# A change to a kernel

A Trainium2 kernel in raw Bass. Each change is traced through the code before it is run; then its result is given, and at the end why.

## The inputs

From the reference program:

~~~python
D_MODEL = 1024
BATCH = 1
SEQ = 1024
DEPTH = 1
N_META = 16
CHUNK = 128
HGRN_HEADS = 4
HGRN_HEAD_DIM = 128
HGRN_WIDTH = HGRN_HEADS * HGRN_HEAD_DIM
CONV_GROUPS = 4
CONV_WIDTH_CH = 512
CONV_K = 3
MIX_WIDTH = HGRN_WIDTH + CONV_WIDTH_CH
IN_PROJ_WIDTH = 4 * HGRN_WIDTH + 3 * CONV_WIDTH_CH
N_EXPERTS = 64
TOP_K = 8
EXPERT_FF = 256
SHARED_FF = 256
ROUTED_SCALE = 2.5
EXPERT_BLOCK = 128
EPS = 1e-6
kernel_name = 'hymba_hgrn2_shortconv_moe'
_drawn_inputs = setup_inputs
def setup_inputs(seed: int = 0) -> dict:
    key = jax.random.key(seed)
    ks = jax.random.split(key, 20)
    nrm = jax.random.normal
    return {
        'x': nrm(ks[0], (BATCH, SEQ, D_MODEL), jnp.float32),
        'meta_tokens': nrm(ks[1], (N_META, D_MODEL), jnp.float32),
        'norm_mix_g': 1.0 + 0.02 * nrm(ks[2], (DEPTH, D_MODEL), jnp.float32),
        'w_in': nrm(ks[3], (DEPTH, D_MODEL, IN_PROJ_WIDTH), jnp.float32) * D_MODEL ** -0.5,
        'lb_table': 0.5 * nrm(ks[4], (DEPTH + 1, HGRN_WIDTH), jnp.float32),
        'hgrn_norm_g': 1.0 + 0.02 * nrm(ks[5], (DEPTH, HGRN_WIDTH), jnp.float32),
        'conv_w': nrm(ks[6], (DEPTH, CONV_K, CONV_WIDTH_CH), jnp.float32) * CONV_K ** -0.5,
        'conv_norm_g': 1.0 + 0.02 * nrm(ks[7], (DEPTH, CONV_WIDTH_CH), jnp.float32),
        'w_out': nrm(ks[8], (DEPTH, MIX_WIDTH, D_MODEL), jnp.float32) * MIX_WIDTH ** -0.5,
        'norm_ffn_g': 1.0 + 0.02 * nrm(ks[9], (DEPTH, D_MODEL), jnp.float32),
        'w_router': nrm(ks[10], (DEPTH, D_MODEL, N_EXPERTS), jnp.float32) * D_MODEL ** -0.5,
        'router_bias': 0.01 * nrm(ks[11], (DEPTH, N_EXPERTS), jnp.float32),
        'w_gate_e': nrm(ks[12], (DEPTH, N_EXPERTS, D_MODEL, EXPERT_FF), jnp.float32) * D_MODEL ** -0.5,
        'w_up_e': nrm(ks[13], (DEPTH, N_EXPERTS, D_MODEL, EXPERT_FF), jnp.float32) * D_MODEL ** -0.5,
        'w_down_e': nrm(ks[14], (DEPTH, N_EXPERTS, EXPERT_FF, D_MODEL), jnp.float32) * EXPERT_FF ** -0.5,
        'w_gate_s': nrm(ks[15], (DEPTH, D_MODEL, SHARED_FF), jnp.float32) * D_MODEL ** -0.5,
        'w_up_s': nrm(ks[16], (DEPTH, D_MODEL, SHARED_FF), jnp.float32) * D_MODEL ** -0.5,
        'w_down_s': nrm(ks[17], (DEPTH, SHARED_FF, D_MODEL), jnp.float32) * SHARED_FF ** -0.5,
        'norm_final_g': 1.0 + 0.02 * nrm(ks[18], (D_MODEL,), jnp.float32),
    }
def setup_inputs(seed=0):
    import zlib
    import numpy as np
    out = dict(_drawn_inputs(seed))
    spreads = {}
    factors = {}
    for name, (base, spread) in spreads.items():
        noise = np.random.default_rng([zlib.crc32(name.encode()), seed]).standard_normal(out[name].shape)
        drawn = base * np.exp(spread * noise) if base else spread * noise
        out[name] = __import__('jax').numpy.asarray(drawn.astype(out[name].dtype))
    for name, factor in factors.items():
        out[name] = (out[name] * factor).astype(out[name].dtype)
    return out
~~~

## The kernel

This version passes the check below. Parts that the changes do not touch are left out, as marked.

~~~python
import concourse.bass as bass
from concourse import mybir
from contextlib import ExitStack
F32 = mybir.dt.float32
F32R = mybir.dt.float32r
I32 = mybir.dt.int32
ALU = mybir.AluOpType
ACT = mybir.ActivationFunctionType
P = 128
D = 1024
KT = D // P
T = 1024
TT = T // P
META = 16
ALL = META + T
HEADS = 4
HW = HEADS * P
E_N = 64
# ... lines 19 to 22 left out
CAP = 160
CAP1 = CAP - P
QUARTERS = P // CAP1
DQ = D // QUARTERS
ITEMS = E_N + (T * TOPK) // CAP + 3
PAIRS = ITEMS // 2
MORE = -(-T // CAP) - 1
CHUNKS = MORE + 1
TABLE_ROWS = E_N * CHUNKS + 1
# ... lines 32 to 34 left out
class Chain:
    def __init__(self, engine, sem):
        self.engine, self.sem, self.base, self.k = engine, sem, 0, 0
    def __call__(self, ins):
        ins.then_inc(self.sem, 1)
# ... lines 40 to 43 left out
        self.steps, self.base, self.k = steps, i * steps + self.start, 0
    def leave(self, turns):
        assert self.k == self.steps, (self.k, self.steps)
        self.base, self.k = self.start + turns * self.steps, 0
def bcast(ap, n):
    return ap.rearrange("p (a o) -> p a o", o=1).to_broadcast([ap.shape[0], ap.shape[1], n])
def shared(nc, tensors):
    with ExitStack() as ctx:
        return [ctx.enter_context(nc.sbuf_tensor(name, shape, F32R)) for name, shape in tensors]
def setup(nc, ctx, ins, K):
    def sb(name, shape, dt=F32):
        return ctx.enter_context(nc.sbuf_tensor(name, shape, dt))
    K.ident = sb("ident", [P, P])
    K.ones = sb("ones", [P, P])
    K.tab = sb("tables", [P, 4 * ITEMS + PAIRS])
    K.idx = [K.tab[:, k * ITEMS:(k + 1) * ITEMS].bitcast(I32) for k in range(2)]
    K.gate = [K.tab[:, (2 + k) * ITEMS:(3 + k) * ITEMS] for k in range(2)]
    K.rest = K.tab[:, 4 * ITEMS:4 * ITEMS + PAIRS].bitcast(I32)
    K.expert = sb("expert", [1, ITEMS], I32)
    K.pairs = sb("pairs", [1, 1], I32)
    K.eps = sb("eps", [P, 1])
    (K.WF,) = shared(nc, (("wf_parts", [P, 4, D]),))
    K.wi = sb("wi", [P, KT, HW])
    slots = K.wi[:, :, :].rearrange("p t n -> p (t n)")
    K.slot = [slots[:, i * D:i * D + D] for i in range(4)]
    (K.WQ,) = shared(nc, (("wq_parts", [P, 6, D]),))
    K.place = sb("place", [P, 2 * 3 * KT * FF])
# ... lines 71 to 77 stand in the diff
        return ctx_out.enter_context(nc.sbuf_tensor(name, shape, dt))
    (WI0,) = shared(nc, (("wi_high", [P, KT, HW]),))
    K.G = keep("G", [P, HEADS, T])
    (WI1,) = shared(nc, (("wi_low", [P, KT, HW]),))
    K.QO = keep("QO", [P, HEADS, T])
    K.V = K.place[:, 0:HEADS * ALL].rearrange("p (c t) -> p c t", t=ALL)
    K.ng = keep("ng", [P, 2, HEADS])
    with ExitStack() as ctx:
        def sb(name, shape, dt=F32):
            return ctx.enter_context(nc.sbuf_tensor(name, shape, dt))
        def ps(name, shape):
            return ctx.enter_context(nc.psum_tensor(name, shape, F32))
        sem = lambda n: ctx.enter_context(nc.semaphore(n))
        VT = sb("VT", [P, TT, HW])
        VM = K.tab[0:META, 0:HW]
        FP = K.G[:, :, :].rearrange("p h t -> p (h t)").rearrange("p (c h t) -> p c h t", c=TT, h=HEADS)
        FM = sb("FM", [P, HEADS, META])
        xt = K.place[:, 0:(TT + 1) * D].rearrange("p (j n) -> p j n", n=D)
        junk = K.place[:, (TT + 1) * D:(TT + 2) * D]
        xs = [K.place[:, (TT + 2 + i) * D:(TT + 3 + i) * D] for i in range(2)]
        (XP,) = shared(nc, (("xn_parts", [P, 2, D]),))
        XN = sb("xn", [P, 2, D])
        xn = [XN[:, i, :].rearrange("p (t n) -> p t n", t=KT) for i in range(2)]
        XM = sb("xm_parts", [P, 2, KT, META], F32R)
# ... lines 102 to 120 left out
        B = K.place[:, (HEADS + 1) * ALL:(HEADS + 1) * ALL + T]
        names = ("Z", "EZ", "SG", "KK", "BB", "QS", "QE", "DK", "KE", "KTS", "VC", "ST", "SCT")
        used = (HEADS + 1) * ALL + T
# ... lines 124 to 134 left out
        LF = Z
        DD, WW = ([spare[:, 2 * D + HW * (2 * k + i):2 * D + HW * (2 * k + i + 1)].rearrange("p (h t) -> p h t", h=HEADS)
                   for i in range(2)] for k in range(2))
        blast = sb("blast", [P, HEADS])
        oml, lb = lbw[:, 3, :], lbw[:, 2, :]
        bank = [ps(f"bank{i}", [P, 512]) for i in range(2)]
        bankm = ps("bankm", [P, 512])
        sc = [ps(f"sc{i}", [P, HEADS * P]) for i in range(2)]
        kt_ps, o_ps, st_ps = ps("kt_ps", [P, HEADS, P]), ps("o_ps", [P, HEADS, P]), ps("st_ps", [P, HEADS, P])
        pt = [s[:, :].rearrange("p (a n) -> p a n", a=4) for s in sc] + [kt_ps, o_ps]
        s_x = [sem(f"x_in{j}") for j in range(4)]
        s_m, s_wi = sem("meta_and_gmix_in"), sem("wi_in")
        s_c0, s_c = sem("consts_cleared"), sem("consts_set")
        s_ss, s_rt, s_rs = sem("squares_summed"), sem("root"), sem("rstd_ready")
        s_xs, s_tr = sem("x_scaled"), sem("x_transposed")
        s_ev, s_hi, s_lo = sem("xT_stored"), sem("xT_high"), sem("xT_low")
        s_w = [sem(f"w_in{i}") for i in range(4)]
        s_mm, s_out = sem("projected"), sem("projection_stored")
        s_cst0, s_cst = sem("masks_cleared"), sem("masks_set")
        s_d, s_t = sem("dve_steps"), sem("turns")
        s_vec, s_conv = sem("vectors_in"), sem("conv_steps")
        s_lbx, s_lbe = sem("lb_shifted"), sem("lb_exp")
        s_wsh, s_wsl = sem("w_high"), sem("w_low")
        s_pw, s_ph, s_pl = [sem(f"late_w_in{i}") for i in range(2)], sem("late_w_high"), sem("late_w_low")
# ... lines 159 to 164 stand in the diff
        s_kq = sem("kq_ready")
        s_o, s_oev, s_st, s_stk = sem("o_ready"), sem("o_stored"), sem("state_term"), sem("state_kept")
        block = ctx.enter_context(nc.Block())
        order = [TT] + list(range(TT))
        L1, L2 = HEADS, TT
        V_GROUPS = TT + 1
        NI = KT // 2
        FQ = V_GROUPS + 5 * L1
        LATE = 4 * HEADS
        CONV = 22
        WI_AT = 2
        def rows_of(c):
            return META if order[c] == TT else P
        @block.sync
        def _(sp):
            def load_x(j):
                if j >= 4:
                    sp.wait_ge(s_x[j - 4], 16)
                sp.dma_start(xt[:, j, :], x[:, j, :]).then_inc(s_x[j % 4], 16)
            sp.dma_start(xt[0:META, TT, :], ins["meta_tokens"]).then_inc(s_m, 16)
            sp.dma_start(gmix[:, :], ins["norm_mix_g"].rearrange("l (p t) -> p (l t)", t=KT)).then_inc(s_m, 16)
            load_x(0)
            load_x(1)
            sp.dma_start(K.wi[:, :, :], w_in[:, :, COL_I:COL_I + HW]).then_inc(s_wi, 16)
            for j in range(2, TT):
                load_x(j)
            for s, col in ((0, COL_F), (1, COL_Q)):
                sp.dma_start(wbuf[s], w_in[:, :, col:col + P]).then_inc(s_w[s], 16)
            sp.dma_start(cw[:, :, :].rearrange("p k h -> p (k h)"), ins["conv_w"].rearrange("l k (h p) -> p (l k h)", p=P),
                         allow_slow_non_contiguous=True).then_inc(s_vec, 16)
            for k, name in enumerate(("hgrn_norm_g", "conv_norm_g")):
                sp.dma_start(K.ng[:, k, :], ins[name].rearrange("l (h p) -> p (l h)", p=P),
                             allow_slow_non_contiguous=True).then_inc(s_vec, 16)
# ... lines 198 to 203 stand in the diff
                    sp.sem_inc(s_t, 1)
                    sp.dma_start(wbuf[s], w_in[:, :, bass.ds(i * P + col, P)]).then_inc(s_w[s], 16)
        @block.gpsimd
        def _(pool):
            pool.memset(K.ident[:, :], 0.0).then_inc(s_c0, 1)
            pool.memset(K.ones[:, :], 1.0).then_inc(s_c, 1)
            pool.memset(K.eps[:, :], EPS).then_inc(s_c, 1)
            pool.wait_ge(s_c0, 1)
            pool.affine_select(out=K.ident[:, :], in_=K.ident[:, :], compare_op=ALU.not_equal, fill=1.0,
                               base=0, pattern=[[-1, P]], channel_multiplier=1).then_inc(s_c, 1)
            pool.memset(restart[:, :, :], 1.0).then_inc(s_cst0, 1)
            pool.memset(masks[:, :, :], 1).then_inc(s_cst0, 1)
            pool.wait_ge(s_cst0, 2)
            pool.memset(restart[:, :, 0:1], 0.0).then_inc(s_cst, 1)
            for l, half in enumerate(LEVELS):
                n = 64 // half
                m = masks[:, l, :].rearrange("p (h b r) -> p h b r", h=HEADS, r=half)
                pool.affine_select(out=m, in_=m, compare_op=ALU.is_ge, fill=0.0, base=0,
                                   pattern=[[0, HEADS], [-2 * half, n], [0, half]], channel_multiplier=1).then_inc(s_cst0, 1)
                pool.wait_ge(s_cst0, 3 + l)
                pool.affine_select(out=m, in_=m, compare_op=ALU.is_ge, fill=0.0, base=half - 1,
                                   pattern=[[0, HEADS], [2 * half, n], [0, half]], channel_multiplier=-1).then_inc(s_cst, 1)
            pool.wait_ge(s_tr, TT + 1)
            def load_late(h, k):
                col = (COL_CV, COL_CV + HW, COL_GB + HW, COL_GB)[k]
                pool.dma_start(raws[k % 2].rearrange("p (t n) -> p t n", t=KT), w_in[:, :, bass.ds(h * P + col, P)]).then_inc(s_pw[k % 2], 16)
            for k in range(2):
                load_late(0, k)
            def store_late(h, k):
                pool.wait_ge(s_pl, h * 4 + (k + 1))
# ... lines 234 to 239 stand in the diff
                    load_late(h + k // 2, (k + 2) % 4)
            def load_parts(h, k):
                pool.wait_ge(s_ps[k % 2], 16 * (2 * h + k // 2 + 1))
                pool.wait_ge(s_mm, FQ + 10 * h + (-2, 0, 3, 6)[k])
                to = (K.WF[:, 0:2, :], WLO[:, :, :])[k % 2]
                pool.dma_start(to, parts_d[:, h * 4 + k, :, :]).then_inc(s_w[2 + k % 2], 16)
            for k in range(4):
                store_late(HEADS - 1, k)
                if k < 2:
                    load_late(HEADS - 1, k + 2)
                else:
                    load_parts(0, k - 2)
            pool.sem_inc(s_conv, CONV)
            pool.wait_ge(s_vec, 64)
            step = Chain(pool, s_conv)
            step.base = CONV
            for h in range(HEADS):
                stored = FQ + 10 * h
                V = K.V[:, h, :]
                y = V[:, META:ALL]
                half = T // 2
                load_parts(h, 2)
                for k in range(2):
                    pool.wait_ge(s_out, stored + 5 + k)
# ... lines 264 to 284 left out
        def _(pe):
# ... lines 286 to 289 left out
            def turned(c):
# ... lines 291 to 294 left out
                rows = xs[c % 2][0:n, :].rearrange("p (k t) -> p t k", t=KT)
# ... lines 296 to 298 left out
            def values(j):
                pe.wait_ge(s_lo, TT + 1 if j == TT else j + 2)
# ... lines 301 to 322 left out
            pe.wait_ge(s_c, 3)
# ... lines 324 to 422 left out
        def _(act):
            def root(c):
# ... lines 425 to 431 left out
                act.activation(junk[0:n, :], xt[0:n, j, :], ACT.Square,
# ... lines 433 to 458 left out
            act.wait_ge(s_c, 3)
            root(0)
            for c in range(TT + 1):
# ... lines 462 to 467 left out
                act.activation(xs[c % 2][0:n, :], xt[0:n, j, :], ACT.Copy, scale=rstd[0:n, j:j + 1]).then_inc(s_xs, 1)
# ... lines 469 to 538 left out
            def turn(h, r, ahead):
# ... lines 540 to 565 left out
                store(base, at + 2, C[:, META + 512:ALL] if r == 0 else B[:, 512:T], bank[1][:, :])
# ... lines 567 to 579 left out
                else:
                    store(base, 4, K.G[:, bass.ds(h, 1), 512:T], bank[1][:, :])
# ... lines 582 to 594 left out
        def _(dve):
# ... lines 596 to 601 left out
            def low(c):
# ... lines 603 to 606 left out
                tt(out, xn[c % 2][:, :, 0:n], h.bitcast(F32), ALU.subtract).then_inc(s_lo, 1)
# ... lines 608 to 617 left out
            for c in range(TT + 1):
# ... lines 619 to 624 left out
                if c >= 2:
                    dve.wait_ge(s_lo, c - 1)
# ... lines 627 to 652 left out
            for k in range(2):
                late_low(L1 - 1, k)
            def clamp(n, src):
                step(ts(Z[:, :, 0:n], src, Z_LOW, None, ALU.max))
                dve.sem_inc(s_zz, 1)
            def sigmoid(heads, n, turn):
                dve.wait_ge(s_ez, turn * 2)
                dve.sem_inc(s_t, 1)
                step(nc.vector.reciprocal(SG[:, heads, 0:n], SG[:, heads, 0:n]))
            def gate(n):
                dve.sem_inc(s_fv, 1)
                step(tt(EZ[:, :, 0:n], EZ[:, :, 0:n], SG[:, :, 0:n], ALU.mult))
            def sums(n, turn):
                step(tt(KK[:, :, 0:n], EZ[:, :, 0:n], bcast(oml, n), ALU.mult))
                dve.wait_ge(s_lf, turn)
                for h in range(HEADS) if n < P else ():
                    last = nc.vector.tensor_tensor_scan(BB[:, h, 0:n], restart[:, h, 0:n], LF[:, h, 0:n], 0.0, ALU.mult, ALU.add)
                if n == P:
                    last = nc.vector.tensor_tensor_scan(BB[:, :, :].rearrange("p h t -> p (h t)"),
                                                        restart[:, :, :].rearrange("p h t -> p (h t)"),
                                                        LF[:, :, :].rearrange("p h t -> p (h t)"), 0.0, ALU.mult, ALU.add)
                step(last)
            def end_log(n):
                step(tt(DK[:, :, 0:n], BB[:, :, n - 1:n].to_broadcast([P, HEADS, n]), BB[:, :, 0:n], ALU.subtract))
# ... lines 677 to 682 stand in the diff
            sums(META, 1)
            end_log(META)
            dve.wait_ge(s_ee, 1)
            step(tt(KE[:, :, 0:META], KK[:, :, 0:META], DK[:, :, 0:META], ALU.mult))
            dve.sem_inc(s_ke, 1)
            clamp(P, FP[:, 0, :, :])
            sigmoid(slice(0, HEADS), P, 2)
            gate(P)
            for k in range(2, 4):
                late_low(L1 - 1, k)
            dve.wait_ge(s_st, 1)
            step(nc.vector.tensor_copy(ST[:, :, :], st_ps[:, :, :]))
            dve.sem_inc(s_stk, 1)
            dve.sem_inc(s_oev, 1)
            dve.sem_inc(s_p, 1)
            sums(P, 2)
            dve.sem_inc(s_kq, 1)
            def halves(x, half):
                v = x.rearrange("p h (b z r) -> p (h b) z r", z=2, r=half)
                return v[:, :, 0, :], v[:, :, 1, :]
            def turn(i, ahead):
                NL = len(LEVELS)
                def logs(l):
                    half = LEVELS[l]
# ... lines 707 to 770 left out
def phase_out_route(nc, ins, K, xn2_d, acc_d, tbl_d):
    w_out = ins["w_out"].rearrange("l (c p) n -> p (l c) n", p=P)
    x = ins["x"].rearrange("b (j p) n -> p (b j) n", p=P)
    G, YC = K.G, K.V[:, :, META:ALL]
    with ExitStack() as ctx:
        def sb(name, shape, dt=F32):
            return ctx.enter_context(nc.sbuf_tensor(name, shape, dt))
        def ps(name, shape):
            return ctx.enter_context(nc.psum_tensor(name, shape, F32))
        sem = lambda n: ctx.enter_context(nc.semaphore(n))
        wo = sb("wo", [P, KT, D])
        wds = K.SW[:, 4 * D:6 * D].rearrange("p (f n) -> p f n", f=2)
        gffn = K.SW[:, 6 * D:7 * D]
        H = [K.SW[:, 7 * D:8 * D], sb("H1", [P, D])[:, :]] + K.slot
        NH = len(H)
        wgs, wus = (K.SW[:, 2 * k * D:2 * (k + 1) * D].rearrange("p (t f) -> p t f", t=KT) for k in range(2))
        work = K.place[:, HEADS * ALL:2 * HEADS * ALL]
        R = [work[:, i * D:i * D + D].rearrange("p (h t) -> p h t", h=2 * HEADS) for i in range(2)]
        X2 = [work[:, (2 + i) * D:(3 + i) * D] for i in range(2)]
        sg = [K.place[:, 2 * HEADS * ALL + i * HW:2 * HEADS * ALL + i * HW + HW].rearrange("p (h t) -> p h t", h=HEADS)
              for i in range(2)]
        junk = K.place[:, 2 * HEADS * ALL + 2 * D:2 * HEADS * ALL + 3 * D]
        tail = K.place[:, 2 * HEADS * ALL + 3 * D:]
        wr = tail[:, 0:KT * E_N].rearrange("p (t n) -> p t n", t=KT)
        bias = tail[:, KT * E_N:(KT + 1) * E_N]
        sh = sb("sh", [P, 2 * TT])
        SC, BI, RE, MK, MS, GT, T1, SL, trash = (sb(n, [P, E_N]) for n in ("SC", "BI", "RE", "MK", "MS", "GT", "T1", "SL", "trash"))
        e0 = sb("e0", [P, E_N])
        m8, s8 = sb("m8", [P, TOPK]), sb("s8", [P, TOPK])
        gs = sb("gs", [P, 1])
# ... lines 801 to 807 stand in the diff
        quarter, side, lowi, rowc, pidx = (sb(n, [P, 1]) for n in ("quarter", "side", "lowi", "rowc", "pidx"))
        rowi = sb("rowi", [ITEMS, 1], I32)
        twos = tail[0:1, (KT + 1) * E_N:(KT + 1) * E_N + 32]
        late = wo[:, 0:2, :].rearrange("p c n -> p (c n)")
        tbl = late[0:ITEMS, 0:2 * CAP].rearrange("i (c w) -> i c w", w=2)
        tbx = late[0:ITEMS, 320:320 + 2 * P].rearrange("i (k a c) -> i k a c", k=2, c=CAP1)
        tbq = late[0:ITEMS, 640:640 + 4 * CAP1].rearrange("i (h q c) -> i h q c", h=2, q=2)
        cnt, ext, inc, le, zero = (late[:, 768 + k * E_N:768 + (k + 1) * E_N] for k in range(5))
        tex, base, rw, exf = (late[:, 1152 + 16 * k:1152 + 16 * k + 1] for k in range(4))
        pr, tj = late[0:1, 1216:1217], late[0:1, 1232:1264]
        ms = [ps(f"ms{i}", [P, HEADS, P]) for i in range(2)]
        op = [ps(f"op{k}", [P, 512]) for k in range(2)]
        td = [ps(f"td{i}", [P, 4, P]) for i in range(2)]
# ... lines 821 to 828 stand in the diff
        s_sq, s_ms, s_rt = sem("squares"), sem("mean_squares"), sem("roots")
        s_y, s_op, s_h2 = sem("mixed"), sem("out_projected"), sem("residual_added")
        s_s2, s_r2, s_x2 = sem("squares_summed2"), sem("root2"), sem("xn2_ready")
        s_t2, s_e2 = sem("xn2_turned"), sem("xn2_kept")
        s_xw = [sem(f"xn2_written{i}") for i in range(2)]
        s_lg, s_sc, s_mk, s_ga, s_rk, s_sl = (sem(n) for n in ("logits", "scores_r", "chosen", "gates_r", "ranks", "ranks_read"))
        s_pay, s_sca, s_ti = sem("payload"), sem("table_scattered"), sem("table_in")
        s_gu, s_sg, s_hs, s_yd, s_a, s_ao = (sem(n) for n in ("shared_gate_up", "sig_shared", "hidden_shared", "shared_out",
                                                             "acc_tile", "acc_written"))
        s_all, s_ct, s_row, s_er = sem("all_chosen"), sem("counted"), sem("item_rows"), sem("experts_row")
        s_tx, s_tp, s_pre = sem("rest_repeated"), sem("table_turned"), sem("first_weights_in")
        s_d = sem("dve_steps2")
        block = ctx.enter_context(nc.Block())
        xn2v = xn2_d[0:T, :].rearrange("(j p) n -> p j n", p=P)
        accv = acc_d[0:T, :].rearrange("(j p) n -> p j n", p=P)
        tbl_rows = tbl_d.rearrange("(i c) w -> i (c w)", c=CAP)
        N_SET = 6
        LAG = 3
        SLOT_TILES = (2, 3, 4)
        def gu_of(j):
            return ms[0] if j == TT - 2 else gub
        @block.sync
        def _(sp):
            for k in range(2):
                sp.dma_start(wo[:, :, 512 * k:512 * k + 512], w_out[:, :, 512 * k:512 * k + 512]).then_inc(s_wo[k], 16)
            sp.dma_start(H[0], x[:, 0, :]).then_inc(s_h[0], 16)
            sp.dma_start(gffn[:, :], ins["norm_ffn_g"].to_broadcast([P, D])).then_inc(s_c, 16)
            sp.dma_start(wr, ins["w_router"].rearrange("l (p t) n -> p (l t) n", t=KT)).then_inc(s_w, 16)
            sp.dma_start(bias, ins["router_bias"].to_broadcast([P, E_N])).then_inc(s_w, 16)
            for j in range(1, NH):
                sp.dma_start(H[j], x[:, j, :]).then_inc(s_h[j], 16)
# ... lines 860 to 874 stand in the diff
            for j in range(TT):
                if j >= 5:
                    write_acc(j - 5)
                    if j - 5 + NH < TT:
                        sp.wait_ge(s_ao, 16 * (j - 4))
                        sp.dma_start(H[j - 5], x[:, j - 5 + NH, :]).then_inc(s_h[j - 5], 16)
                sp.wait_ge(s_x2, j + 1)
                sp.dma_start(xn2v[:, j, :], X2[j % 2]).then_inc(s_xw[j % 2], 16)
            for k in range(2):
                sp.wait_ge(s_xw[k], 16 * (TT // 2))
            sp.wait_ge(s_t2, TT)
            for e in range(2):
                for k, src in enumerate(expert_weights(ins)[:3 - e]):
                    sp.dma_start(K.WR[e][k][:, :].rearrange("p (o t f) -> p o t f", o=1, t=src.shape[2]), src[:, e:e + 1, :, :]) \
                        .then_inc(s_pre, 16)
            for j in range(TT - 5, TT):
                write_acc(j)
            sp.wait_ge(s_ao, 16 * (TT - len(SLOT_TILES)))
# ... lines 893 to 901 stand in the diff
            pool.iota(rowc[:, :], [[0, 1]], base=0, channel_multiplier=CHUNKS, allow_small_or_imprecise_dtypes=True).then_inc(s_k0, 1)
            pool.iota(e0[:, :], [[CHUNKS * CAP, E_N]], base=1, channel_multiplier=0, allow_small_or_imprecise_dtypes=True).then_inc(s_k, 1)
            pool.iota(pidx[:, :], [[0, 1]], base=-E_N, channel_multiplier=1, allow_small_or_imprecise_dtypes=True).then_inc(s_k, 1)
            pool.iota(twos, [[2, 32]], base=1, channel_multiplier=0, allow_small_or_imprecise_dtypes=True).then_inc(s_k, 1)
            pool.iota(pay[:, :, :, 0], [[P, TT], [0, TOPK]], base=0, channel_multiplier=1,
                      allow_small_or_imprecise_dtypes=True).then_inc(s_k, 1)
            pool.wait_ge(s_k0, 4)
            pool.affine_select(out=before[:, :], in_=before[:, :], compare_op=ALU.is_gt, fill=0.0,
                               base=0, pattern=[[1, P]], channel_multiplier=-1).then_inc(s_k, 1)
            pool.affine_select(out=pairsel[:, :], in_=pairsel[:, :], compare_op=ALU.is_ge, fill=0.0,
                               base=0, pattern=[[-2, PAIRS]], channel_multiplier=1).then_inc(s_k0, 1)
# ... lines 913 to 919 stand in the diff
                    pool.indirect_dma_start(tbl_d, bass.IndirectOffsetOnAxis(ap=si[:, j * TOPK + k:j * TOPK + k + 1], axis=0),
                                            pay[:, j, k, :], None).then_inc(s_sca, 16)
            pool.wait_ge(s_row, 1)
            pool.wait_ge(s_sca, 16 * TT * TOPK)
            pool.indirect_dma_start(tbl.rearrange("i c w -> i (c w)"), None, tbl_rows,
                                    bass.IndirectOffsetOnAxis(ap=rowi[:, :], axis=0)).then_inc(s_ti, 16)
            pool.wait_ge(s_ag, 16 * len(SLOT_TILES))
            pool.wait_ge(s_ix, 1)
            pool.indirect_dma_start(K.slot[0], None, xn2_d, bass.IndirectOffsetOnAxis(ap=K.idx[0][:, 0:1], axis=0)) \
                .then_inc(K.s_g[0], 16)
            pool.indirect_dma_start(K.slot[2][:, 0:D // 2], None, xn2_d.rearrange("r (h n) -> (r h) n", h=2), bass.IndirectOffsetOnAxis(ap=K.rest[:, 0:1], axis=0)) \
                .then_inc(K.s_gr, 16)
            pool.indirect_dma_start(K.slot[1], None, xn2_d, bass.IndirectOffsetOnAxis(ap=K.idx[0][:, 1:2], axis=0)) \
                .then_inc(K.s_g[1], 16)
            pool.wait_ge(s_ti, 16)
        @block.tensor
        def _(pe):
            done = {"turn": 0, "down": 0}
            def means(j):
                pe.wait_ge(s_sq, j + 1)
                if j:
                    pe.wait_ge(s_rt, j)
                for k in range(2):
                    last = pe.matmul(ms[k][:, :, :].rearrange("p h t -> p (h t)"), K.ones[:, :],
                                     R[j % 2][:, HEADS * k:HEADS * k + HEADS, :].rearrange("p h t -> p (h t)"), start=True, stop=True)
                last.then_inc(s_ms, 1)
            def project(j, half, part):
                pe.wait_ge(s_y, 2 * j + part + 1)
                if part == 0:
                    if j:
                        pe.wait_ge(s_h2, 2 * (j - 1) + half + 1)
                    else:
                        pe.wait_ge(s_wo[half], 16)
# ... lines 953 to 984 left out
                if j:
                    last = pe.matmul(sm[:, E_N:2 * E_N], K.ones[:, :], MS[:, :], start=False, stop=True)
                last.then_inc(s_rk, 1)
            def hidden(j):
                if j == 0:
                    pe.wait_ge(s_ws, 48)
                else:
                    pe.wait_ge(s_hs, j if gu_of(j) is gub and gu_of(j - 1) is gub else j - 1)
                out = gu_of(j)
                for k, w in enumerate((wgs, wus)):
                    for f in range(2):
                        for t in range(KT):
                            last = pe.matmul(out[:, 2 * k + f, :], w[:, t, f * P:f * P + P], K.xT[:, t, j * P:j * P + P],
                                             start=(t == 0), stop=(t == KT - 1))
                last.then_inc(s_gu, 1)
            def down(j):
                pe.wait_ge(s_hs, j + 1)
                pe.wait_ge(s_e2, done["turn"])
                if j:
                    pe.wait_ge(s_a, j)
                for half in range(2):
                    out = td[half][:, :, :].rearrange("p a n -> p (a n)")
                    for f in range(2):
                        last = pe.matmul(out, hs[:, f, :], wds[:, f, 512 * half:512 * half + 512], start=(f == 0), stop=(f == 1))
# ... lines 1009 to 1018 stand in the diff
                    means(j + 2)
                if j >= 1:
                    turn(j - 1)
                    project(j, 1, 0)
                project(j, 1, 1)
                if j >= 1:
                    logits(j - 1)
                if j >= LAG:
                    hidden(j - LAG)
                if j == TT - 1:
                    turn(j)
                if j >= 1:
                    ranks(j - 1)
                if j >= LAG + 1:
                    down(j - LAG - 1)
            logits(TT - 1)
            hidden(TT - 3)
            ranks(TT - 1)
            down(TT - 4)
            pe.wait_ge(s_all, 1)
            pe.matmul(sm[:, 2 * E_N:3 * E_N], K.ones[:, :], MS[:, :], start=True, stop=True).then_inc(s_ct, 1)
            hidden(TT - 2)
            down(TT - 3)
# ... lines 1042 to 1049 left out
                pe.transpose(op[1][:, 2 * P + k * ITEMS:2 * P + (k + 1) * ITEMS], tbx[:, k, :, :].rearrange("i a c -> i (a c)"),
                             K.ident[0:ITEMS, 0:ITEMS])
            pe.matmul(ms[1][:, 0, 0:PAIRS], tbq[:, :, :, :].rearrange("i h q c -> i (h q c)"), pairsel[:, :],
                      start=True, stop=True).then_inc(s_tp, 1)
            down(TT - 2)
            down(TT - 1)
        @block.scalar
        def _(act):
            def squares(j):
                if j >= 2:
                    act.wait_ge(s_y, 2 * j - 2)
                act.activation(R[j % 2][:, 0:HEADS, :], K.QO[:, :, j * P:j * P + P], ACT.Square)
                act.activation(R[j % 2][:, HEADS:2 * HEADS, :], YC[:, :, j * P:j * P + P], ACT.Square).then_inc(s_sq, 1)
            def roots(j):
                act.wait_ge(s_ms, j + 1)
                for k in range(2):
                    last = act.activation(R[j % 2][:, HEADS * k:HEADS * k + HEADS, :], ms[k][:, :, :], ACT.Sqrt,
                                          bias=K.eps[:, 0:1], scale=1.0 / P)
                last.then_inc(s_rt, 1)
            def keep(j):
                act.wait_ge(s_t2, j + 1)
                for k in range(2):
                    last = act.copy(K.xT[:, 4 * k:4 * k + 4, j * P:j * P + P], td[k][:, :, :])
                last.then_inc(s_e2, 1)
# ... lines 1074 to 1081 stand in the diff
                act.activation(sh[:, TT + j:TT + j + 1], sh[:, j:j + 1], ACT.Sqrt, bias=K.eps[:, 0:1], scale=1.0 / D).then_inc(s_r2, 1)
            def score(j):
                act.wait_ge(s_lg, j + 1)
                if j:
                    act.wait_ge(s_ga, j)
                act.activation(SC[:, :], sm[:, 0:E_N], ACT.Sigmoid).then_inc(s_sc, 1)
            def shared_sigmoid(j):
                act.wait_ge(s_gu, j + 1)
                if j:
                    act.wait_ge(s_hs, j)
                act.activation(sgs[:, :, :], gu_of(j)[:, 0:2, :], ACT.Sigmoid).then_inc(s_sg, 1)
            def gate_sigmoid(j):
                if j >= 2:
                    act.wait_ge(s_y, 2 * j - 2)
                act.activation(sg[j % 2], G[:, :, j * P:j * P + P], ACT.Sigmoid).then_inc(s_sig, 1)
            squares(0)
            roots(0)
            gate_sigmoid(0)
            gate_sigmoid(1)
            squares(1)
            roots(1)
            for j in range(TT):
                if j + 2 < TT:
                    squares(j + 2)
# ... lines 1106 to 1120 left out
        def _(dve):
            step = Chain(dve, s_d)
            tt, ts, stt = nc.vector.tensor_tensor, nc.vector.tensor_scalar, nc.vector.scalar_tensor_tensor
            def mix(j):
# ... lines 1125 to 1144 left out
            def normed(j):
                if j == 0:
                    dve.wait_ge(s_c, 16)
# ... lines 1148 to 1201 left out
            mix(0)
# ... lines 1203 to 1206 left out
            for j in range(TT):
                if j + 1 < TT:
                    mix(j + 1)
# ... lines 1210 to 1225 left out
            step(ts(ext, cnt, float(CAP), None, ALU.is_gt))
            for m in range(2, MORE + 1):
                step(stt(ext, cnt, float(m * CAP), ext, ALU.is_gt, ALU.add))
# ... lines 1229 to 1235 left out
            step(ts(rowi[:, :], rw[0:ITEMS, :], float(TABLE_ROWS - 1), None, ALU.min))
# ... lines 1237 to 1251 left out
            for k in range(2):
                nc.vector.tensor_copy(tbx[:, k, :, :], tbl[:, P:CAP, k].rearrange("i (o c) -> i o c", o=1)
                                      .to_broadcast([ITEMS, QUARTERS, CAP1])).then_inc(s_tx, 1)
            for q in range(2):
                ts(tbq[:, :, q, :], tbl[:, P:CAP, 0].rearrange("i (o c) -> i o c", o=1).to_broadcast([ITEMS, 2, CAP1]),
# ... lines 1257 to 1267 left out
def expert_weights(ins):
    return (ins["w_gate_e"].rearrange("l e (p t) f -> p (l e) t f", t=KT),
            ins["w_up_e"].rearrange("l e (p t) f -> p (l e) t f", t=KT),
            ins["w_down_e"].rearrange("l e (f p) n -> p (l e) f n", p=P))
def phase_experts(nc, ins, K, xn2_d, acc_d, out):
    weights = expert_weights(ins)
    WR = K.WR
    with ExitStack() as ctx:
        def sb(name, shape, dt=F32):
            return ctx.enter_context(nc.sbuf_tensor(name, shape, dt))
        def ps(name, shape):
            return ctx.enter_context(nc.psum_tensor(name, shape, F32))
        sem = lambda n: ctx.enter_context(nc.semaphore(n))
# ... lines 1281 to 1284 left out
        XS = sb("XS", [P, 2, KT, CAP])
        SS = sb("SS", [P, 2, CAP])
        HF = [sb(f"HF{i}", [P, 2, CAP]) for i in two]
# ... lines 1288 to 1295 left out
        halves_d = xn2_d.rearrange("r (h n) -> (r h) n", h=2)
        acc_q = acc_d.rearrange("r (j n) -> (r j) n", j=QUARTERS)
        gu = [ps(f"gu{f}", [P, 2, CAP]) for f in two]
# ... lines 1299 to 1312 left out
        junk = [sb(f"junkf{i}", [P, D]) for i in two]
# ... lines 1314 to 1317 left out
        accv = acc_d[0:T, :].rearrange("(j p) n -> p j n", p=P)
        outv = out.rearrange("b (j p) n -> p (b j) n", p=P)
        turn = {e: sem(f"turn_{e}") for e in ("sp", "pool")}
# ... lines 1321 to 1325 left out
        def _(sp):
# ... lines 1327 to 1332 left out
                        sp.sem_inc(turn["sp"], 1)
                        sp.wait_ge(s_yr, n - 1)
                        sp.sem_inc(turn["sp"], 1)
                    elif k == 0:
                        sp.wait_ge(s_gu, n * 2 - 2)
                        sp.sem_inc(turn["sp"], 1)
# ... lines 1339 to 1346 left out
            sp.dma_start(gf[:, :], ins["norm_final_g"].rearrange("(o n) -> o n", o=1).to_broadcast([P, D])).then_inc(s_gf, 16)
# ... lines 1348 to 1354 left out
            sp.sem_inc(turn["sp"], 1)
# ... lines 1356 to 1364 left out
        def _(pool):
            def gather(q, n):
# ... lines 1367 to 1369 left out
                pool.indirect_dma_start(XG[q][:, :], None, xn2_d, bass.IndirectOffsetOnAxis(ap=gi[q][:, :], axis=0)) \
# ... lines 1371 to 1381 left out
            def add_rows(n, q):
# ... lines 1383 to 1395 left out
                pool.indirect_dma_start(acc_d, bass.IndirectOffsetOnAxis(ap=si[q][0][:, :], axis=0), YE[q][:, :], None,
# ... lines 1397 to 1442 left out
        def _(pe):
# ... lines 1444 to 1464 left out
            def down_rest(q, n):
# ... lines 1466 to 1469 left out
                for f in two:
                    for j in range(QUARTERS):
                        last = pe.matmul(yr[j * CAP1:(j + 1) * CAP1, :], HF[q][:, f, P:CAP], raw[:, f, j * DQ:(j + 1) * DQ],
# ... lines 1473 to 1520 left out
        def _(act):
# ... lines 1522 to 1530 left out
            def keep_rest(h, m):
                act.wait_ge(s_tr, m + 1)
                act.copy(XS[:, :, 4 * h:4 * h + 4, P:CAP],
# ... lines 1534 to 1577 left out
            for j in range(TT):
# ... lines 1579 to 1581 left out
                act.activation(junk[j % 2][:, :], A[j][:, :], ACT.Square, accum_out=ss[:, j:j + 1]).then_inc(s_s, 1)
# ... lines 1583 to 1614 left out
                    turn_(i, q, 2)
            step.leave(last)
            turn_(last, 0, 2)
            turn_(last, 1, 1)
            turn_(last + 1, 0, 0)
            dve.wait_ge(s_gf, 16)
            for j in range(TT):
                dve.wait_ge(s_r, j + 2)
                nc.vector.reciprocal(rt[:, j:j + 1], rt[:, j:j + 1]).then_inc(s_rc, 1)
                dve.wait_ge(s_rc, j + 1)
                nc.vector.scalar_tensor_tensor(A[j][:, :], A[j][:, :], rt[:, j:j + 1], gf[:, :], ALU.mult, ALU.mult).then_inc(s_o, 1)
def build(nc, ins, out):
    xn2_d = nc.dram_tensor("xn2_rows", (T + CAP, D), F32, kind="Internal").ap()
    acc_d = nc.dram_tensor("acc_rows", (T + CAP, D), F32, kind="Internal").ap()
    tbl_d = nc.dram_tensor("slot_table", (TABLE_ROWS * CAP, 2), F32, kind="Internal").ap()
    parts_d = nc.dram_tensor("late_parts", (P, 4 * HEADS, 2, D), F32R, kind="Internal").ap()
    class Kept:
        pass
    K = Kept()
    with ExitStack() as ctx:
        setup(nc, ctx, ins, K)
        with ExitStack() as wide:
            (K.XH,) = shared(nc, (("xT_high", [P, KT, T]),))
            K.xT = wide.enter_context(nc.sbuf_tensor("xT", [P, KT, T], F32))
# ... lines 1639 to 1645 stand in the diff
        "w_router", "router_bias", "w_gate_e", "w_up_e", "w_down_e", "w_gate_s", "w_up_s", "w_down_s", "norm_final_g"]
def kernel(**inputs):
    import numpy as np
    import concourse.bacc as bacc
    from concourse.bass_utils import run_bass_kernel_spmd
    nc = bacc.Bacc("TRN2", target_bir_lowering=False, num_devices=1)
    arrays, ins = {}, {}
    for name in _INS:
        a = np.ascontiguousarray(inputs[name])
        arrays[f"in_{name}"] = a
        ins[name] = nc.dram_tensor(f"in_{name}", a.shape, mybir.dt.from_np(a.dtype), kind="ExternalInput").ap()
    out = nc.dram_tensor("out_0", (1, T, D), F32, kind="ExternalOutput").ap()
    build(nc, ins, out)
    r = run_bass_kernel_spmd(nc, [arrays], core_ids=[0])
    return r.results[0]["out_0"]
~~~

## The check

Each version is built for the chip and then run in the instruction-level simulator with its race detector on. The run must end, and the outputs must be finite and agree with the reference within bounds. A version can fail by a data race, a semaphore race, a deadlock, NaN or inf, wrong values, a read of memory that it has not written, or a refusal by the build. The simulator fills memory that was never written with NaN and refuses most reads of bytes that still belong to an earlier tile.

## Change 1, to the kernel above

~~~diff
--- before.py
+++ after.py
@@ -71,7 +71,7 @@
     K.s_g = [ctx.enter_context(nc.semaphore(f"gathered{i}")) for i in range(2)]
     K.s_gr = ctx.enter_context(nc.semaphore("rest_gathered"))
     K.WR = [[K.place[:, (3 * i + k) * KT * FF:(3 * i + k + 1) * KT * FF] for k in range(3)] for i in range(2)]
-def phase_front(nc, ctx_out, ins, K, parts_d):
+def phase_front(nc, ctx_out, ins, K, parts_d, xn2_d, acc_d, tbl_d):
     w_in = ins["w_in"].rearrange("l (p t) n -> p (l t) n", t=KT)
     x = ins["x"].rearrange("b (j p) n -> p (b j) n", p=P)
     def keep(name, shape, dt=F32):
@@ -159,6 +159,9 @@
         s_ps = [sem(f"late_w_stored{i}") for i in range(2)]
         s_ez, s_zz, s_fv, s_lf = sem("exp_z"), sem("z_held"), sem("f_ready"), sem("log_f")
         s_cp = sem("chunk_copied")
+        s_blank, s_blanks = sem("blank_rows"), sem("blank_rows_written")
+        blank, fill = xs[0], xs[1][:, 0:2 * CAP].rearrange("p (c w) -> p c w", w=2)
+        tbl_rows = tbl_d.rearrange("(i c) w -> i (c w)", c=CAP)
         s_dd, s_ww0, s_ww, s_s, s_p = sem("decay_logs"), sem("decays"), sem("factors"), sem("scores"), sem("scores_kept")
         s_de, s_ee = sem("end_logs"), sem("end_decays")
         s_ke, s_kt, s_kts = sem("k_end"), sem("k_end_turned"), sem("k_end_stored")
@@ -198,6 +201,14 @@
             sp.wait_ge(s_tr, TT + 1)
             sp.dma_start(lbt[:, :, :], ins["lb_table"].rearrange("l (h p) -> p l h", p=P),
                          allow_slow_non_contiguous=True).then_inc(s_vec, 16)
+            sp.wait_ge(s_blank, 3)
+            for a in range(0, TABLE_ROWS, P):
+                n = min(P, TABLE_ROWS - a)
+                sp.dma_start(tbl_rows[a:a + n, :], fill[0:n, :, :].rearrange("i c w -> i (c w)")).then_inc(s_blanks, 16)
+            for a in range(T, T + CAP, P):
+                n = min(P, T + CAP - a)
+                sp.dma_start(xn2_d[a:a + n, :], blank[0:n, :]).then_inc(s_blanks, 16)
+                sp.dma_start(acc_d[a:a + n, :], blank[0:n, :]).then_inc(s_blanks, 16)
             with sp.Fori(1, L1) as i:
                 for s, col in ((0, COL_F), (1, COL_Q)):
                     sp.wait_ge(s_wsl, i * 2 + (NI + s - 1))
@@ -234,6 +245,10 @@
                 pool.sem_inc(s_t, 1)
                 pool.dma_start(parts_d[:, bass.ds(h * 4 + k, 1), :, :], duo[k % 2].rearrange("p (o k) n -> p o k n", o=1)) \
                     .then_inc(s_ps[k % 2], 16)
+            pool.wait_ge(s_lo, TT + 1)
+            pool.memset(blank, 0.0).then_inc(s_blank, 1)
+            pool.iota(fill[:, :, 0], [[1, CAP]], base=T, channel_multiplier=0, allow_small_or_imprecise_dtypes=True).then_inc(s_blank, 1)
+            pool.memset(fill[:, :, 1:2], 0.0).then_inc(s_blank, 1)
             with pool.Fori(0, HEADS - 1) as h:
                 for k in range(4):
                     store_late(h, k)
@@ -677,6 +692,7 @@
                 dve.sem_inc(s_de, 1)
             dve.wait_ge(s_out, FQ - 2)
             dve.wait_ge(s_cst, 1 + len(LEVELS))
+            dve.wait_ge(s_blanks, 16 * (-(-TABLE_ROWS // P) + 2 * -(-CAP // P)))
             clamp(META, FM[:, :, :])
             sigmoid(slice(0, HEADS), META, 1)
             gate(META)
@@ -801,7 +817,6 @@
         si = sb("si", [P, TT * TOPK], I32)
         pay = sb("pay", [P, TT, TOPK, 2])
         before = sb("before", [P, P])
-        fill = sb("fill", [P, CAP, 2])
         sgs, hs = sb("sgs", [P, 2, P]), sb("hs", [P, 2, P])
         pairsel = sb("pairsel", [ITEMS, PAIRS])
         par = sb("par", [ITEMS, 2])
@@ -821,8 +836,7 @@
         gub = ps("gub", [P, 4, P])
         sm = ps("sm", [P, 4 * E_N])
         s_w, s_ws = sem("router_in"), sem("shared_in")
-        s_wo, s_c, s_z = [sem(f"wo_in{i}") for i in range(2)], sem("gffn_in"), sem("zero_row")
-        s_zo, s_fi, s_fo = sem("zero_rows_written"), sem("table_blank"), sem("table_blank_written")
+        s_wo, s_c = [sem(f"wo_in{i}") for i in range(2)], sem("gffn_in")
         s_h = [sem(f"h_in{i}") for i in range(NH)]
         s_k0, s_k = sem("patterns_cleared"), sem("patterns_set")
         s_sig, s_ag, s_ix = sem("sigmoids"), sem("slots_written"), sem("indices_ready")
@@ -860,15 +874,6 @@
             sp.dma_start(wgs, ins["w_gate_s"].rearrange("l (p t) n -> p (l t) n", t=KT)).then_inc(s_ws, 16)
             sp.dma_start(wus, ins["w_up_s"].rearrange("l (p t) n -> p (l t) n", t=KT)).then_inc(s_ws, 16)
             sp.dma_start(wds[:, :, :], ins["w_down_s"].rearrange("l (f p) n -> p (l f) n", p=P)).then_inc(s_ws, 16)
-            sp.wait_ge(s_fi, 2)
-            for a in range(0, TABLE_ROWS, P):
-                n = min(P, TABLE_ROWS - a)
-                sp.dma_start(tbl_rows[a:a + n, :], fill[0:n, :, :].rearrange("i c w -> i (c w)")).then_inc(s_fo, 16)
-            sp.wait_ge(s_z, 1)
-            for a in range(T, T + CAP, P):
-                n = min(P, T + CAP - a)
-                sp.dma_start(xn2_d[a:a + n, :], junk[0:n, :]).then_inc(s_zo, 16)
-                sp.dma_start(acc_d[a:a + n, :], junk[0:n, :]).then_inc(s_zo, 16)
             def write_acc(j):
                 sp.wait_ge(s_a, j + 1)
                 sp.dma_start(accv[:, j, :], H[j % NH]).then_inc(s_ag if j in SLOT_TILES else s_ao, 16)
@@ -893,9 +898,6 @@
             sp.wait_ge(s_pre, 16 * 5)
         @block.gpsimd
         def _(pool):
-            pool.memset(junk, 0.0).then_inc(s_z, 1)
-            pool.iota(fill[:, :, 0], [[1, CAP]], base=T, channel_multiplier=0, allow_small_or_imprecise_dtypes=True).then_inc(s_fi, 1)
-            pool.memset(fill[:, :, 1:2], 0.0).then_inc(s_fi, 1)
             pool.memset(before[:, :], 1.0).then_inc(s_k0, 1)
             pool.memset(pairsel[:, :], 1.0).then_inc(s_k0, 1)
             pool.iota(lowi[:, :], [[0, 1]], base=0, channel_multiplier=1, allow_small_or_imprecise_dtypes=True).then_inc(s_k0, 1)
@@ -913,7 +915,6 @@
             pool.wait_ge(s_k0, 5)
             pool.affine_select(out=pairsel[:, :], in_=pairsel[:, :], compare_op=ALU.is_ge, fill=0.0,
                                base=1, pattern=[[2, PAIRS]], channel_multiplier=-1).then_inc(s_k, 1)
-            pool.wait_ge(s_fo, 16 * -(-TABLE_ROWS // P))
             for j in range(TT):
                 pool.wait_ge(s_pay, j + 1)
                 for k in range(TOPK):
@@ -1009,10 +1010,10 @@
                 last.then_inc(s_yd, 1)
                 done["down"] += 1
             means(0)
-            means(1)
             for j in range(TT):
                 project(j, 0, 0)
                 if j == 0:
+                    means(1)
                     project(j, 1, 0)
                 project(j, 0, 1)
                 if j + 2 < TT:
@@ -1074,8 +1075,6 @@
             def row_squares(j):
                 if j:
                     act.wait_ge(s_s2, j)
-                else:
-                    act.wait_ge(s_zo, 64)
                 act.wait_ge(s_h2, 2 * j + 2)
                 act.activation(junk, H[j % NH], ACT.Square, accum_out=sh[:, j:j + 1]).then_inc(s_s2, 1)
                 act.wait_ge(s_s2, j + 1)
@@ -1639,7 +1638,7 @@
             with ExitStack() as mix:
                 (K.XL,) = shared(nc, (("xT_low", [P, KT, T]),))
                 K.SW = mix.enter_context(nc.sbuf_tensor("SW", [P, KT * T], F32))
-                phase_front(nc, mix, ins, K, parts_d)
+                phase_front(nc, mix, ins, K, parts_d, xn2_d, acc_d, tbl_d)
                 phase_out_route(nc, ins, K, xn2_d, acc_d, tbl_d)
         phase_experts(nc, ins, K, xn2_d, acc_d, out)
 _INS = ["x", "meta_tokens", "norm_mix_g", "w_in", "lb_table", "hgrn_norm_g", "conv_w", "conv_norm_g", "w_out", "norm_ffn_g",
~~~

### Trace

1. The hunks, in order.
- `phase_front` takes `xn2_d`, `acc_d`, `tbl_d`.
- New semaphores `s_blank`, `s_blanks`. `blank` is `xs[0]`, `fill` is `xs[1][:, 0:320]`, both views of `K.place`. New view `tbl_rows`.
- SP: `wait_ge(s_blank, 3)`, then DMAs from `fill` to `tbl_rows` and from `blank` to rows T..T+CAP of `xn2_d` and `acc_d`, each +16 on `s_blanks`.
- Pool: `wait_ge(s_lo, TT + 1)`, memset of `blank`, iota and memset of `fill`, each +1 on `s_blank`.
- DVE: wait on `s_blanks` before `clamp(META, ...)`.
- Route phase: tensor `fill` removed.
- Semaphores `s_z`, `s_zo`, `s_fi`, `s_fo` removed.
- SP blanking DMAs removed, with their waits on `s_fi` and `s_z`.
- Pool memset of `junk` and the two `fill` writes removed.
- Pool wait on `s_fo` removed.
- PE: `means(1)` moves to after `project(0, 0, 0)`.
- ACT: wait on `s_zo` removed.
- `build` passes the new arguments.

2. Counts. `MORE` = ceil(1024/160) − 1 = 6, `CHUNKS` = 7, `TABLE_ROWS` = 449. The table loop has a = 0, 128, 256, 384 and n = 128, 128, 128, 65, so 4 DMAs. The row loop has a = 1024 (n = 128) and a = 1152 (n = 32), two DMAs each, so 4. The total is 8 × 16 = 128. The DVE wait is 16 × (4 + 2 × 2) = 128, the full count. The Trainium skill, "DMA: Bandwidth & Descriptors", warns that partial counts on a shared semaphore prove nothing. This wait asks for the final total only. `s_blank` gets three increments and its one wait is for 3. The removed `s_zo` value of 64 agrees with the four row DMAs.

3. Operands. Pool memset and iota write SBUF fp32, which is legal for GpSimd. `fill[0:n]` flattened is [n, 320] and a `tbl_rows` row is CAP × 2 = 320. `blank[0:n]` is [n, 1024]. No DMA casts, so SP may issue them. The iota writes the even columns and the memset the odd ones, so they are disjoint and cover all 320. All three writes come before SP's `s_blank ≥ 3`.

4. Can the Pool writes overtake earlier users of `xs`? `xs[0]` is columns 10240..11264 of `K.place` and `xs[1]` is 11264..12288, the end of `place` if FF is the 256 of the reference. ACT writes `xs[c % 2]` and increments `s_xs`. PE reads it in `turned(c)`. Pool already executes `pool.wait_ge(s_tr, TT + 1)` before `load_late`, so all nine chunks (c = 0..8) have been transposed. The last readers are c = 8 on `xs[0]` and c = 7 on `xs[1]`. The added `s_lo ≥ 9` is later still: `low(c)` reads `xn` and increments `s_lo` once per chunk, and PE's `values` waits for the same value 9. The `s_tr` wait closes the suspicion for the printed users.

5. Do later users of those bytes collide with the DMA reads? After the transposes, `place` is reused. `K.V` ends at 4160, `B` spans 5200..6224, and `used` = 6224. The work tiles `Z`, `EZ`, …, `SCT` are laid out in lines 124 to 134, which are left out. Thirteen tiles of 512 columns from 6224 would end at 12880, past 12288, so not all of them fit there. Some may still cover `xs`. The first printed use of the group is `clamp(META, ...)` writing `Z`, directly behind the new `s_blanks ≥ 128` wait. ACT's writes to `EZ` and `LF` follow `s_zz` and `s_fv`, which DVE raises after that point. For `VC`, `KTS`, `SCT` and for `raws`, `duo`, `wbuf`, `spare`, the placement is left out. No printed line puts them on `xs` ahead of the wait.

6. Deadlock on SP? SP stalls at `s_blank ≥ 3` before its `Fori(1, L1)`. Pool needs `s_tr ≥ 9`, issues two `load_late` DMAs, then needs `s_lo ≥ 9`. `low(c)` belongs to the x stage, and the x loads, the `K.wi` load and the first `wbuf` pair are all issued before the stall. Nothing in the stalled loop (heads 1 to 3) feeds `s_lo` in the printed lines.

7. Deadlock on Pool or DVE? The Pool loop `store_late(h, k)` is delayed until `s_lo ≥ 9`. It waits on `s_pl`, which `late_low` raises. The order of `late_low` calls against `low(8)` is partly left out. The printed ones, `late_low(L1 - 1, k)`, come after the c loop. The DVE wait on `s_blanks` follows `s_out ≥ FQ - 2` = 27. By then SP has long issued the eight DMAs, since they precede its loop and depend only on step 6. No cycle forms here.

8. Removed waits in the route phase.
- `s_fo` ordered the blank table before the scatters into `tbl_d`. DVE has now seen `s_blanks = 128` in the first phase. Each scatter waits on `s_pay ≥ j + 1`, downstream of DVE's routing work in the later phase, so the order carries through.
- `s_z` and `s_zo` guarded `junk` between the memset, the DMA reads and ACT's Square output. The memset and those DMAs are gone, so ACT is the only user, and consecutive writes are ordered by `s_s2 ≥ j`.
- `s_zo` also ordered the pad rows of `xn2_d` and `acc_d` before the gathers. Those wait on `s_ix` and `s_ag`, again behind the DVE wait.
- No printed use of the four removed semaphores remains. Freed SBUF shifts later tensors down and adds no space.

9. `means(1)` moved. The PE order is now `means(0)`, `project(0,0,0)`, `means(1)`, `project(0,1,0)`, `project(0,0,1)`, `means(2)`. `means(1)` keeps its waits `s_sq ≥ 2` and `s_rt ≥ 1`, so `ms` has been read by `roots(0)` before it is overwritten. `project(0,0,0)` needs `s_y ≥ 1` from `mix(0)` and `s_wo[0]`. Does `mix(0)` depend on `means(1)`? Its body is left out. On ACT, `roots(0)` and both `gate_sigmoid` calls precede `roots(1)`, which is the only printed waiter on `s_ms ≥ 2`. So the tile 0 inputs are ready without it. `s_ms` still counts 1, 2, 3 in order.

10. Does `means(1)` disturb the open accumulation in `op[0]`? The Trainium skill, "PSUM — Partial Sum Buffer", states that a starting matmul clears the written bits of its own bank only. `ms[k]` is [P, 4, 128] fp32, 2 KiB, and `op[0]` is [P, 512], 2 KiB. With two `td` and `gub` that makes seven full banks, and `sm` takes 1 KiB of the eighth. The group in `op[0]` is untouched by starts in `ms[0]` and `ms[1]`.

11. Weighing. The counts match, the operands are legal, no wait cycle appears, and each removed wait is either replaced or no longer needed. The riskiest new access is the DMA read of `blank` and `fill` out of `xs`, whose bytes later tiles may reuse. The line `dve.wait_ge(s_blanks, ...)` before `clamp(META, ...)` closes it for the printed writers, and `pool.wait_ge(s_tr, TT + 1)` closes the earlier side. The remaining risk is a race with an alias in the omitted layout. The version should pass.

Verdict before the run: it passes the check (chance of passing: 77 in 100).

### Result

The version passed the check. It also gave the right result on a Trainium2 chip.

## Why change 1 passed

A near version failed with a data race:

~~~text
RaceCondition: Single-core race (core 0)
WRITE(xn_parts) without proper synchronization with prior op WRITE(xn) which is Pool instruction #29, but this WRITE is only synchronized with Pool instructions through #25.
Prior Instruction I-149 :  PL Memset wait:S[xT_low]>=9 out=[dt.float32@xn_set:[[2048, 128], [1, 1024]]] mode=Const constant=0  update:S[blank_rows]++1
Current Instruction I-1613 : ACT Activation out=[dt.float32r@xn_parts_set:[[2048, 128], [1, 1024]]] in=[dt.float32@place_set+3072:[[12288, 128], [1, 1024]], 0, 1, 0] func=ActivationFunctionType.Copy  update:S[late_w_high]++1
~~~

From that version to this one (the hunks that bear on the fault; 2 others are left out):

~~~diff
--- before.py
+++ after.py
@@ -161,5 +161,5 @@
         s_cp = sem("chunk_copied")
         s_blank, s_blanks = sem("blank_rows"), sem("blank_rows_written")
-        blank, fill = XN[:, 0, :], XN[:, 1, 0:2 * CAP].rearrange("p (c w) -> p c w", w=2)
+        blank, fill = xs[0], xs[1][:, 0:2 * CAP].rearrange("p (c w) -> p c w", w=2)
         tbl_rows = tbl_d.rearrange("(i c) w -> i (c w)", c=CAP)
         s_dd, s_ww0, s_ww, s_s, s_p = sem("decay_logs"), sem("decays"), sem("factors"), sem("scores"), sem("scores_kept")
@@ -697,4 +693,5 @@
             dve.wait_ge(s_out, FQ - 2)
             dve.wait_ge(s_cst, 1 + len(LEVELS))
+            dve.wait_ge(s_blanks, 16 * (-(-TABLE_ROWS // P) + 2 * -(-CAP // P)))
             clamp(META, FM[:, :, :])
             sigmoid(slice(0, HEADS), META, 1)
~~~

The weak point is the SBUF that stages the blank rows. The rule comes from the code and the message: between Pool's memset and the end of the eight DMAs, no other engine may write those bytes.

The near version used `XN[:, 0, :]`. `shared()` releases `xn_parts` on return and `xn` is allocated next with the same shape `[P, 2, D]`; the message treats them as the same bytes. It names the pair: I-149, Pool's memset of `xn` behind `xT_low >= 9`, and I-1613, an ACT copy into `xn_parts` that raises `late_w_high`. That copy is ordered after Pool #25 only, and the memset is #29. The copy is not printed; it likely stages the late weights. `s_lo >= 9` covers the earlier readers of `xn`, not that writer.

This version has `blank, fill = xs[0], xs[1][:, 0:2 * CAP]...`, columns 10240 to 11584 of `K.place`. Their last printed reader, `turned(c)`, is done at `pool.wait_ge(s_tr, TT + 1)`. The ACT copy reads `place_set+3072`, 1024 columns, clear of them. Later reuse by DVE, and by work that waits on DVE, is held by `dve.wait_ge(s_blanks, ...)` = 16 × (4 + 2 × 2) = 128, the full count that the Trainium skill, "DMA: Bandwidth & Descriptors", requires before data counts as landed. The `xs` version without that wait: not run.

The trace in hindsight. Steps 4, 5 and 11 decided it: earlier users of `xs` end at `s_tr >= 9`, later printed writers follow `s_blanks >= 128`.

The message confirms step 4's assumed end of `place`: its row is 12288. Step 5's doubt about an alias in the omitted layout is settled for this run: no race was reported on `xs`, and the ACT copy named in the near version's message writes `xn_parts`.

Resting on left-out lines or a guess: step 5 (ACT's writes to `EZ` and `LF`, tile placement), steps 6 and 7 (bodies of `low` and `late_low`, the timing of SP's eight DMAs), step 8 (where `s_pay` and `s_ix` are raised), step 9 (`mix(0)`).

To carry over. When a change borrows an existing SBUF buffer to stage a DMA in another phase, list every name that covers those bytes, including tensors released by `shared()` and reallocated. Check for later writers on other engines as well as earlier readers, and hold reuse behind the DMAs' full completion count.
